# A change to a kernel

A Trainium2 kernel in Tile. Each change is traced through the code before it is run; then its result is given, and at the end why.

## The reference

~~~python
import numpy as np
def setup_inputs():
    B, S, D = (16, 2048, 1024)
    return {'x': np.random.randn(B, S, D).astype(np.float32), 'w': np.random.randn(D, D).astype(np.float32), 'decay': (0.9 * np.random.rand(D) + 0.05).astype(np.float32)}
def reference(x, w, decay):
    B, S, D = x.shape
    xw = x @ w
    out = np.zeros_like(xw)
    out[:, 0, :] = xw[:, 0, :].copy()
    for t in range(1, S):
        out[:, t, :] = decay[None, :] * out[:, t - 1, :] + xw[:, t, :]
    return out.astype(np.float32)
import numpy as _np_drawn
_drawn = setup_inputs
def setup_inputs():
    _np_drawn.random.seed(47498954)
    return _drawn()
~~~

## The kernel

This version passes the check below.

~~~python
import dataclasses
from contextlib import ExitStack
import concourse.bass as bass
import concourse.tile as tile
from concourse import mybir
from concourse._compat import with_exitstack
from concourse.masks import make_identity
FP32 = mybir.dt.float32
BF16 = mybir.dt.bfloat16
ALU = mybir.AluOpType
def _ap(ap_obj: bass.AP, new_ap, extra_offset=0):
    return dataclasses.replace(
        ap_obj,
        ap=[list(p) for p in new_ap],
        offset=ap_obj.offset + extra_offset,
    )
@with_exitstack
def kernel_body(
    ctx: ExitStack,
    tc: tile.TileContext,
    x: bass.AP,
    w: bass.AP,
    decay: bass.AP,
    out: bass.AP,
):
    nc = tc.nc
    pin = tc.keep_in_program_order
    B, S, D = x.shape
    assert w.shape == (D, D)
    NQ = 4
    P = 32
    CQ = D // NQ
    K = CQ // P
    M = K // 2
    TL = 512
    NJ = TL // P
    NC = S // TL
    R = K // 2
    CH = D // 2
    CR = CH // NQ
    const = ctx.enter_context(tc.tile_pool(name="const", bufs=1))
    sb = ctx.enter_context(tc.tile_pool(name="sb", bufs=1))
    psp = ctx.enter_context(tc.tile_pool(name="psp", bufs=1, space=bass.MemoryType.PSUM))
    turns = {}
    def ring(pool, name, count, shape, dtype=FP32):
        i = turns[name] = turns.get(name, -1) + 1
        return pool.tile(shape, dtype, name=f"{name}{i % count}")
    def quad(q):
        return slice(q * P, (q + 1) * P)
    chunks = [(b, c * TL) for b in range(B) for c in range(NC)]
    nch = len(chunks)
    groups = [[c, c + 1] for c in range(0, nch, 2)]
    for g in groups:
        assert chunks[g[0]][0] == chunks[g[1]][0]
    dec = const.tile([128, K], FP32, name="dec")
    dec2 = psp.tile([128, 512], FP32, name="dec2")
    wsb = const.tile([128, K, K, NQ, P], BF16, name="wsb")
    wcols = wsb.rearrange("p k (h r) q i -> p k h q r i", h=2)
    def ot_tile(nj):
        return ring(sb, "ot", 4, [128, nj, CR])
    xb_of = {}
    xw_of = {}
    xt_of = {}
    def load(c, q, j0=0, j1=NJ):
        b, t0 = chunks[c]
        if c not in xb_of:
            xb_of[c] = ring(sb, "xb", 3, [128, NJ, CQ], BF16)
        pin(nc.gpsimd.dma_start(
            out=xb_of[c][quad(q), j0:j1],
            in_=_ap(x, [[D, P], [P * D, j1 - j0], [1, CQ]],
                    (b * S + t0 + j0 * P) * D + q * CQ)))
    def turn(c, j0=0, j1=NJ):
        if c not in xw_of:
            xw_of[c] = ring(sb, "xw", 2, [128, M, NJ, P, 2], BF16)
        src = xb_of[c][:, j0:j1].rearrange("p j c -> p (j c)").bitcast(FP32)
        dst = xw_of[c].rearrange("p m j i e -> p (m j i e)").bitcast(FP32)
        pin(nc.vector.transpose(
            out=dst.rearrange("p (m j i) -> p j m i", m=M, i=P)[:, j0:j1],
            in_=src.rearrange("p (j m c) -> p j m c", m=M, c=P)))
    def part(c, copy, m0, m1, j0=0, j1=NJ):
        if c not in xt_of:
            xt_of[c] = ring(sb, "xt", 5, [128, M, 2, TL], BF16)
        src = xw_of[c][:, m0:m1, j0:j1].rearrange("p m j i e -> p m e (j i)")
        pin(copy(out=xt_of[c][:, m0:m1, :, j0 * P:j1 * P], in_=src))
    def matmul(ps, n, k, xt, t0=0, t1=TL, start=0):
        pin(nc.tensor.matmul(
            out=ps[:, t0:t1],
            lhsT=wsb[:, k, n].rearrange("p q i -> p (q i)"),
            rhs=xt[:, k // 2, k % 2, t0:t1],
            start=(k == 0 and t0 == start),
            stop=(k == K - 1),
        ))
    last = {}
    class Tile:
        def __init__(self, g, n, ps, ot):
            self.b, self.t0 = chunks[g[0]]
            self.T = TL * len(g)
            self.n, self.ps, self.ot = n, ps, ot
            self.final = g == [nch - 1]
            if len(g) == 2:
                self.paired = n % R != R - 1
            else:
                self.paired = n % 2 == 0 and not (self.final and n == K - 2)
            self.so = ring(sb, "so", 4, [128, 2 * TL + 2])
            self.prev = None if self.t0 == 0 else last[n]
            if self.t0 + self.T < S:
                last[n] = const.tile([128, 1], FP32, name=f"keep{n}", bufs=2)
                self.keep = last[n]
            else:
                self.keep = None
        def decayed(self, src):
            h = ring(sb, "h", 4, [128, TL])[:, 0:self.T // 2]
            pin(nc.scalar.activation(
                out=h, in_=src, func=mybir.ActivationFunctionType.Copy,
                scale=dec[:, self.n:self.n + 1]))
            return h
        def pair(self):
            if not self.paired:
                return
            T = self.T
            self.xs = ring(sb, "xs", 3, [128, 2 * TL])[:, 0:T]
            pin(nc.scalar.copy(out=self.xs, in_=self.ps))
            g = self.decayed(self.ps[:, 0:T:2])
            if self.prev is None:
                pin(nc.gpsimd.memset(self.so[:, 1:2], 0.0))
            else:
                pin(nc.scalar.copy(out=self.so[:, 1:2], in_=self.prev))
            pin(nc.gpsimd.tensor_tensor(
                out=self.xs[:, 1:T:2], in0=g, in1=self.xs[:, 1:T:2], op=ALU.add))
        def scan(self):
            T, n, so = self.T, self.n, self.so
            if self.paired:
                pin(nc.vector.tensor_tensor_scan(
                    out=so[:, 3:T + 2:2],
                    data0=dec2[:, n:n + 1].to_broadcast([128, T // 2]),
                    data1=self.xs[:, 1:T:2],
                    initial=0.0 if self.prev is None else self.prev,
                    op0=ALU.mult,
                    op1=ALU.add,
                ))
            else:
                parts = self.ps if isinstance(self.ps, tuple) else (self.ps,)
                size = T // len(parts)
                before = 0.0 if self.prev is None else self.prev
                for i, ps in enumerate(parts):
                    t = 2 + i * size
                    pin(nc.vector.tensor_tensor_scan(
                        out=so[:, t:t + size],
                        data0=dec[:, n:n + 1].to_broadcast([128, size]),
                        data1=ps,
                        initial=before,
                        op0=ALU.mult,
                        op1=ALU.add,
                    ))
                    before = so[:, t + size - 1:t + size]
        def complete(self):
            T, so = self.T, self.so
            if self.paired:
                h = self.decayed(so[:, 1:T + 1:2])
                pin(nc.gpsimd.tensor_tensor(
                    out=so[:, 2:T + 2:2], in0=h, in1=self.xs[:, 0:T:2], op=ALU.add))
            if self.keep is not None:
                pin(nc.scalar.copy(out=self.keep, in_=so[:, T + 1:T + 2]))
        def back(self):
            T, n = self.T, self.n
            pin(nc.vector.transpose(
                out=self.ot[:, :, n % R * P:(n % R + 1) * P],
                in_=self.so[:, 2:T + 2].rearrange("p (i t) -> p i t", t=P)))
            if self.final:
                if n % 2:
                    self.store(n - 1, n + 1)
            elif n % R == R - 1:
                self.store(n + 1 - R, n + 1)
        def store(self, n0, n1):
            c0 = n0 % R * P
            size = (n1 - n0) * P
            for q in (0, 2, 1, 3):
                pin(nc.sync.dma_start(
                    out=_ap(out, [[D, P], [P * D, self.T // P], [1, size]],
                            (self.b * S + self.t0) * D + n0 // R * CH + q * CR + c0),
                    in_=self.ot[quad(q), :, c0:c0 + size]))
    room = [ot_tile(2 * NJ).rearrange("p j c -> p (j c)") for _ in range(2)]
    size = M * CH
    stage = {(0, 0): room[0][:, 0:size],
             (0, 1): room[0][:, size:size * 3 // 2].bitcast(BF16),
             (1, 0): room[1][:, 0:size // 2].bitcast(BF16),
             (1, 1): room[1][:, size // 2:size].bitcast(BF16)}
    def load_w(queue, h, e):
        for q in range(NQ):
            pin(queue.dma_start(
                out=stage[h, e][quad(q)].rearrange("p (m d) -> p m d", m=M),
                in_=_ap(w, [[2 * D, P], [2 * P * D, M], [1, CH]],
                        (q * CQ + e) * D + h * CH)))
    def settle(h, e, m, copy):
        src = stage[h, e][:, m * CH:(m + 1) * CH]
        pin(copy(out=wcols[:, 2 * m + e, h],
                 in_=src.rearrange("p (q r i) -> p q r i", q=NQ, r=R)))
    idle = const.tile([128, TL], BF16, name="idle")
    spare = ring(psp, "spare", 1, [128, TL])
    rows = const.tile([128, 2, P], FP32, name="rows")
    pin(nc.vector.memset(idle, 0.0))
    pin(nc.vector.memset(rows, 0.0))
    for _ in range(34):
        pin(nc.tensor.matmul(out=spare, lhsT=idle[:, 0:128], rhs=idle, start=True, stop=True))
    H = NJ // 2
    halves = ((0, H), (H, NJ))
    load_w(nc.sync, 0, 0)
    for q in range(NQ):
        pin(nc.sync.dma_start(
            out=rows[q * P:q * P + R],
            in_=_ap(decay, [[P, R], [CH, 2], [1, P]], q * CR)))
    for j0, j1 in halves:
        for q in range(NQ):
            load(0, q, j0, j1)
    load_w(nc.gpsimd, 0, 1)
    for j0, j1 in halves:
        for q in range(NQ):
            load(1, q, j0, j1)
    load_w(nc.gpsimd, 1, 0)
    load_w(nc.gpsimd, 1, 1)
    for q in range(NQ):
        load(2, q)
    def enter(c, j0, j1):
        turn(c, j0, j1)
        part(c, nc.vector.tensor_copy, 0, 2, j0, j1)
        part(c, nc.scalar.copy, 2, M, j0, j1)
    for e in range(2):
        for m in range(M):
            settle(0, e, m, nc.vector.tensor_copy if m < M // 2 else nc.scalar.copy)
        if e == 0:
            for j0, j1 in halves:
                enter(0, j0, j1)
    cols = const.tile([128, 2, P], FP32, name="cols")
    pin(nc.vector.transpose(out=cols, in_=rows))
    pin(nc.vector.tensor_copy(
        out=dec.rearrange("p (h r) -> p h r", h=2), in_=cols[:, :, 0:R]))
    pin(nc.vector.tensor_tensor(out=dec2[:, 0:K], in0=dec, in1=dec, op=ALU.mult))
    for j0, j1 in halves:
        enter(1, j0, j1)
    for m in range(M):
        settle(1, 0, m, nc.vector.tensor_copy)
    agenda = {}
    loads = []
    def at(step, f, *args):
        agenda.setdefault(step, []).append(lambda: f(*args))
    def turn_and_load(c):
        turn(c)
        if 2 <= c < nch - 3:
            loads.extend((c + 3, q) for q in range(NQ))
    for m in range(M):
        at(0, settle, 1, 1, m, nc.vector.tensor_copy)
    steps = {2: (3, 3, 4), 3: (4, 5, 5), 4: (7, 8, 10)}
    for gi, g in enumerate(groups):
        for l, c in enumerate(g):
            if c > 1:
                ahead = (-7, -6, -4) if l else (-11, -10, -8)
                when = steps.get(c, [gi * K + s for s in ahead])
                at(when[0], turn_and_load, c)
                at(when[1], part, c, nc.scalar.copy, 0, 2)
                at(when[2], part, c, nc.scalar.copy, 2, M)
    waiting = []
    def behind(new):
        if new is not None:
            new.pair()
        before = waiting[-1] if waiting else None
        if before is not None and before.paired:
            before.scan()
        if new is not None and not new.paired:
            new.scan()
        if before is not None:
            before.complete()
        waiting.append(new)
        if len(waiting) == 4:
            waiting.pop(0)
        for tl, lag in ((waiting[0] if len(waiting) == 3 else None, True),
                        (before, False)):
            if tl is not None and tl.paired == lag:
                tl.back()
    loads.extend((c, q) for c in (3, 4) for q in range(NQ))
    slots = [(g, n) for g in groups[:-1] for n in range(K)]
    slots += [(groups[-1], n) for n in range(R)]
    slots += [([c], n) for c in groups[-1] for n in range(R, K)]
    for step, (g, n) in enumerate(slots):
        T = TL * len(g)
        if n % R == 0:
            ot = ot_tile(NJ * len(g))
        if step == 0:
            heads = [ring(psp, "ps", 3, [128, T]) for _ in range(3)]
            firsts = [ps[:, 0:TL] for ps in heads] + [spare]
            for j0, j1 in halves:
                for k in range(0, K, 2):
                    for i in range(R):
                        matmul(firsts[i], i, k, xt_of[0], j0 * P, j1 * P)
            for k in range(1, K, 2):
                for i in range(R):
                    matmul(firsts[i], i, k, xt_of[0])
            for j0, j1 in halves:
                for i in range(2):
                    for k in range(K):
                        matmul(heads[i][:, TL:T], i, k, xt_of[1], j0 * P, j1 * P, j0 * P)
        if step < R:
            if n < 3:
                ps, second = heads[n], heads[n][:, TL:T]
            else:
                second = ring(psp, "ps", 3, [128, TL])
                ps = (spare, second)
            if n >= 2:
                for k in range(K):
                    matmul(second, n, k, xt_of[1])
        else:
            if len(g) == 2 or n % R < 3:
                ps = ring(psp, "ps", 3, [128, T])
            else:
                ps = ring(psp, "spare", 1, [128, TL])
            for k in range(K):
                for l, c in enumerate(g):
                    matmul(ps[:, l * TL:(l + 1) * TL], n, k, xt_of[c])
        behind(Tile(g, n, ps, ot))
        for f in agenda.pop(step, []):
            f()
        for _ in range(2 if len(loads) > NQ else 1):
            if loads:
                load(*loads.pop(0))
    behind(None)
    behind(None)
    assert not agenda and not loads
_INS = ['x', 'w', 'decay']
_OUTS = [((16, 2048, 1024), 'float32')]
def kernel(**inputs):
    import numpy as _np
    import concourse.bacc as _bacc
    import concourse.tile as _tile
    from concourse import mybir as _mybir
    from concourse.bass_utils import run_bass_kernel_spmd as _run
    nc = _bacc.Bacc("TRN2", target_bir_lowering=False, num_devices=1)
    arrays, args = {}, []
    for name in _INS:
        a = _np.ascontiguousarray(inputs[name])
        if a.dtype.kind in "iu":
            a = a.astype(_np.int64)
        arrays[f"in_{name}_dram"] = a
        args.append(nc.dram_tensor(f"in_{name}_dram", a.shape, _mybir.dt.from_np(a.dtype), kind="ExternalInput").ap())
    for i, (shape, dtype) in enumerate(_OUTS):
        dt = _mybir.dt.from_np(_np.dtype(dtype))
        args.append(nc.dram_tensor(f"out_{i}_dram", shape, dt, kind="ExternalOutput").ap())
    with _tile.TileContext(nc) as tc:
        kernel_body(tc, *args)
    r = _run(nc, [arrays], core_ids=[0])
    got = tuple(r.results[0][f"out_{i}_dram"] for i in range(len(_OUTS)))
    return got[0]
~~~

## The check

Each version is built for the chip and then run in the instruction-level simulator with its race detector on. The run must end, and the outputs must be finite and agree with the reference within bounds. A version can fail by a data race, a semaphore race, a deadlock, NaN or inf, wrong values, a read of memory that it has not written, or a refusal by the build. The simulator fills memory that was never written with NaN and refuses most reads of bytes that still belong to an earlier tile. Tile gives a tile its slot at its first write; tiles of one tag take their slots in the order in which the code first writes them, while other ready work may be reordered; a deadlock over slots is found when the kernel is built.

## Change 1, to the kernel above

~~~diff
--- before.py
+++ after.py
@@ -92,15 +92,12 @@
         ))
     last = {}
     class Tile:
-        def __init__(self, g, n, ps, ot):
+        def __init__(self, g, n, ps, ot, there):
             self.b, self.t0 = chunks[g[0]]
             self.T = TL * len(g)
-            self.n, self.ps, self.ot = n, ps, ot
+            self.n, self.ps, self.ot, self.there = n, ps, ot, there
             self.final = g == [nch - 1]
-            if len(g) == 2:
-                self.paired = n % R != R - 1
-            else:
-                self.paired = n % 2 == 0 and not (self.final and n == K - 2)
+            self.paired = n % R != R - 1 and not (self.final and n == K - 2)
             self.so = ring(sb, "so", 4, [128, 2 * TL + 2])
             self.prev = None if self.t0 == 0 else last[n]
             if self.t0 + self.T < S:
@@ -166,11 +163,11 @@
             pin(nc.vector.transpose(
                 out=self.ot[:, :, n % R * P:(n % R + 1) * P],
                 in_=self.so[:, 2:T + 2].rearrange("p (i t) -> p i t", t=P)))
-            if self.final:
-                if n % 2:
-                    self.store(n - 1, n + 1)
-            elif n % R == R - 1:
-                self.store(n + 1 - R, n + 1)
+            self.there.add(n)
+            size = 2 if self.final else R
+            n0 = n // size * size
+            if self.there.issuperset(range(n0, n0 + size)):
+                self.store(n0, n0 + size)
         def store(self, n0, n1):
             c0 = n0 % R * P
             size = (n1 - n0) * P
@@ -181,18 +178,20 @@
                     in_=self.ot[quad(q), :, c0:c0 + size]))
     room = [ot_tile(2 * NJ).rearrange("p j c -> p (j c)") for _ in range(2)]
     size = M * CH
-    stage = {(0, 0): room[0][:, 0:size],
-             (0, 1): room[0][:, size:size * 3 // 2].bitcast(BF16),
-             (1, 0): room[1][:, 0:size // 2].bitcast(BF16),
-             (1, 1): room[1][:, size // 2:size].bitcast(BF16)}
-    def load_w(queue, h, e):
+    stage = {(0, 0, 0): room[0][:, 0:size // 2],
+             (0, 0, M // 2): room[0][:, size // 2:size * 3 // 4].bitcast(BF16),
+             (0, 1, 0): room[0][:, size:size * 3 // 2].bitcast(BF16),
+             (1, 0, 0): room[1][:, 0:size // 2].bitcast(BF16),
+             (1, 1, 0): room[1][:, size // 2:size].bitcast(BF16)}
+    def load_w(queue, h, e, m0=0, m1=M):
         for q in range(NQ):
             pin(queue.dma_start(
-                out=stage[h, e][quad(q)].rearrange("p (m d) -> p m d", m=M),
-                in_=_ap(w, [[2 * D, P], [2 * P * D, M], [1, CH]],
-                        (q * CQ + e) * D + h * CH)))
+                out=stage[h, e, m0][quad(q)].rearrange("p (m d) -> p m d", m=m1 - m0),
+                in_=_ap(w, [[2 * D, P], [2 * P * D, m1 - m0], [1, CH]],
+                        (q * CQ + m0 * 2 * P + e) * D + h * CH)))
     def settle(h, e, m, copy):
-        src = stage[h, e][:, m * CH:(m + 1) * CH]
+        m0 = M // 2 if (h, e) == (0, 0) and m >= M // 2 else 0
+        src = stage[h, e, m0][:, (m - m0) * CH:(m - m0 + 1) * CH]
         pin(copy(out=wcols[:, 2 * m + e, h],
                  in_=src.rearrange("p (q r i) -> p q r i", q=NQ, r=R)))
     idle = const.tile([128, TL], BF16, name="idle")
@@ -204,7 +203,7 @@
         pin(nc.tensor.matmul(out=spare, lhsT=idle[:, 0:128], rhs=idle, start=True, stop=True))
     H = NJ // 2
     halves = ((0, H), (H, NJ))
-    load_w(nc.sync, 0, 0)
+    load_w(nc.sync, 0, 0, 0, M // 2)
     for q in range(NQ):
         pin(nc.sync.dma_start(
             out=rows[q * P:q * P + R],
@@ -212,6 +211,7 @@
     for j0, j1 in halves:
         for q in range(NQ):
             load(0, q, j0, j1)
+    load_w(nc.gpsimd, 0, 0, M // 2, M)
     load_w(nc.gpsimd, 0, 1)
     for j0, j1 in halves:
         for q in range(NQ):
@@ -224,12 +224,13 @@
         turn(c, j0, j1)
         part(c, nc.vector.tensor_copy, 0, 2, j0, j1)
         part(c, nc.scalar.copy, 2, M, j0, j1)
+    for m in range(2):
+        settle(0, 0, m, (nc.vector.tensor_copy, nc.scalar.copy)[m])
+    for j0, j1 in halves:
+        enter(0, j0, j1)
     for e in range(2):
-        for m in range(M):
-            settle(0, e, m, nc.vector.tensor_copy if m < M // 2 else nc.scalar.copy)
-        if e == 0:
-            for j0, j1 in halves:
-                enter(0, j0, j1)
+        for m in range(0 if e else 2, M):
+            settle(0, e, m, (nc.vector.tensor_copy, nc.scalar.copy)[m % 2])
     cols = const.tile([128, 2, P], FP32, name="cols")
     pin(nc.vector.transpose(out=cols, in_=rows))
     pin(nc.vector.tensor_copy(
@@ -239,51 +240,60 @@
         enter(1, j0, j1)
     for m in range(M):
         settle(1, 0, m, nc.vector.tensor_copy)
-    agenda = {}
-    loads = []
-    def at(step, f, *args):
-        agenda.setdefault(step, []).append(lambda: f(*args))
+    slots = [(g, n) for g in groups[:-1] for n in range(K)]
+    slots += [([c], n) for c in groups[-1] for n in range(K)]
+    tiles = []
     def turn_and_load(c):
         turn(c)
         if 2 <= c < nch - 3:
             loads.extend((c + 3, q) for q in range(NQ))
-    for m in range(M):
-        at(0, settle, 1, 1, m, nc.vector.tensor_copy)
-    steps = {2: (3, 3, 4), 3: (4, 5, 5), 4: (7, 8, 10)}
-    for gi, g in enumerate(groups):
-        for l, c in enumerate(g):
-            if c > 1:
-                ahead = (-7, -6, -4) if l else (-11, -10, -8)
-                when = steps.get(c, [gi * K + s for s in ahead])
-                at(when[0], turn_and_load, c)
-                at(when[1], part, c, nc.scalar.copy, 0, 2)
-                at(when[2], part, c, nc.scalar.copy, 2, M)
-    waiting = []
-    def behind(new):
-        if new is not None:
-            new.pair()
-        before = waiting[-1] if waiting else None
-        if before is not None and before.paired:
-            before.scan()
-        if new is not None and not new.paired:
-            new.scan()
-        if before is not None:
-            before.complete()
-        waiting.append(new)
-        if len(waiting) == 4:
-            waiting.pop(0)
-        for tl, lag in ((waiting[0] if len(waiting) == 3 else None, True),
-                        (before, False)):
-            if tl is not None and tl.paired == lag:
-                tl.back()
-    loads.extend((c, q) for c in (3, 4) for q in range(NQ))
-    slots = [(g, n) for g in groups[:-1] for n in range(K)]
-    slots += [(groups[-1], n) for n in range(R)]
-    slots += [([c], n) for c in groups[-1] for n in range(R, K)]
+    loads = [(c, q) for c in (3, 4) for q in range(NQ)]
+    deeds = {
+        "P": lambda s: tiles[s].pair(),
+        "S": lambda s: tiles[s].scan(),
+        "C": lambda s: tiles[s].complete(),
+        "B": lambda s: tiles[s].back(),
+        "T": turn_and_load,
+        "X": lambda c: part(c, nc.scalar.copy, 0, 2),
+        "Y": lambda c: part(c, nc.scalar.copy, 2, M),
+        "W": lambda m: settle(1, 1, m, nc.vector.tensor_copy),
+        "L": lambda i: load(*loads.pop(0)) if loads else None,
+    }
+    agenda = {
+        0: "P0 W0 W1 W2 W3 L L",
+        1: "P1 S0 L L",
+        2: "P2 S1 C0 L L",
+        3: "S2 S3 C1 C2 B0 B1 B3 L L",
+        4: "P4 C3 T2 X2 Y2 B2 L",
+        5: "P5 S4 C4 T3 X3 L",
+        6: "P6 S5 C5 Y3 B4 L",
+        7: "S6 S7 C6 B5 L",
+        8: "P8 C7 T4 X4 B6 B7 L",
+    }
+    later = {}
+    for c in range(4, nch):
+        first = c // 2 * K
+        ahead = (7, 6, 4) if c % 2 else (11, 10, 8)
+        for letter, a in zip("TXY", ahead):
+            if c > 4 or letter == "Y":
+                later.setdefault(first - a, []).append(f"{letter}{c}")
+    def usual(s):
+        paired = [t.paired for t in tiles]
+        do = [f"P{s}"] if paired[s] else []
+        if paired[s - 1]:
+            do.append(f"S{s - 1}")
+        if not paired[s]:
+            do.append(f"S{s}")
+        do.append(f"C{s - 1}")
+        if paired[s - 2]:
+            do.append(f"B{s - 2}")
+        if not paired[s - 1]:
+            do.append(f"B{s - 1}")
+        return do + later.get(s, []) + ["L"] * (2 if len(loads) > NQ else 1)
     for step, (g, n) in enumerate(slots):
         T = TL * len(g)
         if n % R == 0:
-            ot = ot_tile(NJ * len(g))
+            ot, there = ot_tile(NJ * len(g)), set()
         if step == 0:
             heads = [ring(psp, "ps", 3, [128, T]) for _ in range(3)]
             firsts = [ps[:, 0:TL] for ps in heads] + [spare]
@@ -315,15 +325,13 @@
             for k in range(K):
                 for l, c in enumerate(g):
                     matmul(ps[:, l * TL:(l + 1) * TL], n, k, xt_of[c])
-        behind(Tile(g, n, ps, ot))
-        for f in agenda.pop(step, []):
-            f()
-        for _ in range(2 if len(loads) > NQ else 1):
-            if loads:
-                load(*loads.pop(0))
-    behind(None)
-    behind(None)
-    assert not agenda and not loads
+        tiles.append(Tile(g, n, ps, ot, there))
+        for deed in agenda[step].split() if step in agenda else usual(step):
+            deeds[deed[0]](int(deed[1:] or 0))
+    end = len(slots)
+    for deed in f"C{end - 1} B{end - 1}".split():
+        deeds[deed[0]](int(deed[1:]))
+    assert not loads
 _INS = ['x', 'w', 'decay']
 _OUTS = [((16, 2048, 1024), 'float32')]
 def kernel(**inputs):
~~~

### Trace

1. The hunks in order.
 - `Tile` gains `there`. `paired` becomes one rule for every group size.
 - `back` marks `n` in `there` and stores when a set is complete.
 - `stage[0, 0]` is split into an FP32 part and a BF16 part inside `room[0]`. `load_w` takes `m0, m1`, and `settle` picks the part.
 - The second half of w's (0,0) part now loads on `nc.gpsimd`.
 - `enter(0, ...)` moves after two `settle` calls, and the copies alternate engines.
 - `slots` now splits all 8 n of the last group by chunk.
 - `behind` and the old `agenda` are replaced by a string table for steps 0 to 8, plus `later` and `usual(s)`.
 - The ending is `C263 B263`, with only `assert not loads`.

2. Constants: K=8, M=4, R=4, NJ=16, CH=512, nch=64. That gives 31*8 + 2*8 = 264 slots.

3. Does the split staging fit and address correctly?
 - `size` = 2048. `room[0]` is 32*128 = 4096 FP32.
 - (0,0,0) takes 0:1024 FP32, which is 2*512. (0,0,2) takes 1024:1536 FP32, seen as 1024 BF16, also 2*512. (0,1,0) takes 2048:3072, seen as 2048 BF16. None overlap.
 - The source row is q*256 + m0*64 + e + 2p + 64m. For m0=2 this begins at the third 64-row block, as `settle` expects.
 - The casting load is issued by GpSimd, where the Trainium skill's DMA page says a cast must be issued. The FP32 part on sync does not cast.
 - `settle` runs m=0,1 first, then m=2,3 for e=0, then m=0..3 for e=1. All eight `wcols` blocks of h=0 are written, so this hunk holds.

4. Are `so` slots (4) free in the new table?
 - Tile 4 first writes so0 in P4 at step 4, and B0 is at step 3. Tile 5 writes at 5, with B1 at 3.
 - Tile 6 writes at 6, with B2 at 4. Tile 7 writes at 7, with B3 at 3.
 - Tile 8 writes at 8, with B4 at 6. Tile 9 follows B5 at 7.
 - The last reader always precedes the next writer.

5. `xs` has 3 slots. P4, P5 and P6 reuse those of tiles 0, 1 and 2, whose C deeds are at steps 2, 3 and 3. P8 reuses tile 4's, with C4 at 5. No cycle appears.

6. PSUM: three two-bank `ps` tiles, `spare` and `dec2` make 8 banks.
 - Step 3's `second` takes ps0, read by P0 at step 0. Steps 4 and 5 take ps1 and ps2, after P1 and P2.
 - Step 6 takes ps0 after S3 at step 3. Step 7 takes ps1 after P4. Step 8 takes ps2 after P5.
 - Every release lies earlier in the text.

7. Deeds per tile, 0 to 8.
 - P for 0,1,2,4,5,6,8. S for 0 to 7. C for 0 to 7. B for 0 to 7.
 - Step 9 calls `usual(9)`: P9, S8 (`paired[8]` is true), C8. `paired[7]` is false, so B7 is not repeated there. B8 comes at step 10.
 - B2 at step 4 completes the set 0..3 after B0 B1 B3, so the store runs once. No tile is lost.

8. Loads.
 - `loads` starts with 8 entries, for chunks 3 and 4. Steps 0 to 3 pop two each, emptying it.
 - T2 at step 4 adds chunk 5. Steps 4 to 7 pop its four quadrants. T5 at step 9 finds them issued.
 - T3 at step 5 adds chunk 6. Its last quadrant is popped at step 10, before T6 at 24-11 = 13. Additions stop at chunk 63.

9. Next, the X, Y and T deeds, which write `xt`. Chunks 0 and 1 are done by `enter`. Chunk 2 has T2 X2 Y2 at step 4. Chunk 3 has T3 X3 at 5 and Y3 at 6. Step 8 is the first to read `xt_of[2]` and `xt_of[3]`, so both are complete.

10. Chunk 4: the table's step 8 has `T4 X4` and no Y4. Where is Y4?
 - `for c in range(4, nch)` gives c=4: `first = c // 2 * K` = 16.
 - c is even, so `ahead` = (11, 10, 8).
 - `if c > 4 or letter == "Y"` keeps only Y, with a=8. So `later[8] = ["Y4"]`.

11. Is `later[8]` ever consulted? The loop runs `agenda[step].split() if step in agenda else usual(step)`. The keys of `agenda` are 0 to 8, so step 8 takes the string `"P8 C7 T4 X4 B6 B7 L"`. `later` is read only in `usual`, through `later.get(s, [])`, and `usual(8)` is never called. Y4 is dropped. The removed code placed this copy explicitly at step 10, from `4: (7, 8, 10)`.

12. Does some other line write that part? `part` is called only through `enter`, X and Y. X4 is `part(c, nc.scalar.copy, 0, 2)`, which writes `xt_of[4][:, 0:2]`. `xt_of[4][:, 2:4]` has no writer. The old `assert not agenda` is gone, and `assert not loads` does not notice.

13. Who reads it? Step 16 has g=[4,5], n=0. `matmul(...)` uses `rhs=xt[:, k // 2, k % 2, t0:t1]`, so k=4..7 read m=2 and m=3 of `xt_of[4]`. The ring has 5 names and chunk 4 is its fifth use, so the name is `xt4`, never used before. Those bytes are thus not even stale chunk data. They were never written through this tile, and are NaN in the simulator.

14. Other chunks: chunk 5 has T at 9, X at 10, Y at 12, all past the table. Chunk 6 has 13, 14, 16. Chunk 63 has 241, 242, 244, before its first use at 256. Only Y4 falls on a table step.

15. The tail: chunk 62 is at steps 248 to 255 and chunk 63 at 256 to 263. Steps 251, 255, 259 and 263 use `spare` with T=512, one bank. For the final chunk n=6 and n=7 are both unpaired: `usual(263)` gives S263, C262, B262, then the end adds C263 B263. P261 is absent only where unpaired. The pair sets store correctly.

16. Ranking. The missing Y4 is certain on every schedule and is first met by the k=4 matmul of step 16. Nothing found in steps 0 to 15 fails. The build has no evident reason to object, since the tile has a first write from X4 and no wait cycle arises. The forecast is a read of never-written `xt4` bytes. If the read itself were let through, NaN would follow in the outputs for n=0 onward.

Verdict before the run: it reads memory that it has not written, or goes out of bounds (chance of passing: 3 in 100).

### Result

The version read memory that it had not written, or went out of bounds.

~~~text
RuntimeError: Attempt to read data for sbuf tensor xt4_510 (id: 68) accessed memory that's uninitialized
~~~

## Trying a fix

Steps 10 to 13 of the trace found this fault. The message's xt4_510 is chunk 4's `xt` tile: `Y4` was filed in `later[8]`, which no step consults, so k=4 to 7 at step 16 read unwritten bytes. A repair must issue `Y4` after T4 and before step 16.

~~~diff
--- before.py
+++ after.py
@@ -269,13 +269,12 @@
         6: "P6 S5 C5 Y3 B4 L",
         7: "S6 S7 C6 B5 L",
-        8: "P8 C7 T4 X4 B6 B7 L",
+        8: "P8 C7 T4 X4 Y4 B6 B7 L",
     }
     later = {}
-    for c in range(4, nch):
+    for c in range(5, nch):
         first = c // 2 * K
         ahead = (7, 6, 4) if c % 2 else (11, 10, 8)
         for letter, a in zip("TXY", ahead):
-            if c > 4 or letter == "Y":
-                later.setdefault(first - a, []).append(f"{letter}{c}")
+            later.setdefault(first - a, []).append(f"{letter}{c}")
     def usual(s):
         paired = [t.paired for t in tiles]
@@ -290,5 +289,5 @@
         if not paired[s - 1]:
             do.append(f"B{s - 1}")
-        return do + later.get(s, []) + ["L"] * (2 if len(loads) > NQ else 1)
+        return do + later.pop(s, []) + ["L"] * (2 if len(loads) > NQ else 1)
     for step, (g, n) in enumerate(slots):
         T = TL * len(g)
@@ -332,5 +331,5 @@
     for deed in f"C{end - 1} B{end - 1}".split():
         deeds[deed[0]](int(deed[1:]))
-    assert not loads
+    assert not later and not loads
 _INS = ['x', 'w', 'decay']
 _OUTS = [((16, 2048, 1024), 'float32')]
~~~

`Y4` now follows T4 and X4 in step 8, filling m=2 and m=3 eight steps before their first read, and before T6 reuses xw0 at step 13. Chunk 4 takes a fresh xt4, so no slot wait is added. Entries in `later` run from step 9 to 244 and are each popped once, so the new assertion should hold. The remaining risk is a numeric or ordering fault that the early stop hid; the tail and store sets recount cleanly. Chance of passing: 91 in 100.

The patched version passed the check.

The run confirms that the missing Y4 was the fault; the patched version was not run on a chip. The patch cures it, since the copy now writes the missing half of `xt4` before its first reader. It gives up nothing of the change and adds no ordering beyond the copy's place. `assert not later and not loads` catches entries left in `later`; no run tested that hunk alone. Placing Y4 at step 10, through `later`, is another place to mend.

## Why change 1 failed

The rule, that bytes must be written before they are read, comes from the check and the message. Before the change, `at(when[2], part, c, nc.scalar.copy, 2, M)` placed the copy at step 10, every step popped its agenda, and `assert not agenda` refused leftovers. By the code a chip would be harmed (not run): half the contraction for chunk 4 would use leftover SBUF bytes, in all eight n.

The trace in hindsight. The forecast before the run was right, and steps 10 to 13 decided it.

Step 15 is false in "`usual(263)` gives S263, C262, B262". Tile 261 is n = 5 and paired, so `if paired[s - 2]` also gives B261: the list is S263, C262, B261, B262. Its "P261 is absent only where unpaired" misleads too, since P261 is issued in `usual(261)`. Step 9 is false where it says that the T deeds write `xt`: `turn` writes the `xw` tile, and only `part`, called by `enter` and by X and Y, writes `xt`. None of these touches the fault.

The patched version's pass bears out, in the simulator, what steps 3 to 8 concluded: staging split, rings, banks, deed table and load order. The trace named no second fault, and none showed.

To carry over. When a generated schedule is split between a fixed table for early steps and a dictionary read only on the others, list every dictionary key that falls inside the table's range and check that the table itself does that work, at some step after its inputs are ready and before its first reader. Check too whether the removed code's end assertion on leftover work has a successor.
